# A change to a kernel

A Trainium2 kernel in raw Bass. Each change is traced through the code before it is run; then its result is given, and at the end why.

## The inputs

From the reference program:

~~~python
D_MODEL = 2048
BATCH = 1
SEQ = 256
DEPTH = 1
MOBA_HEADS = 8
MOBA_HEAD_DIM = 128
MOBA_WIDTH = MOBA_HEADS * MOBA_HEAD_DIM
MOBA_BLOCK = 256
MOBA_TOPK = 3
MOBA_Q_CHUNK = 64
PARTIAL_ROPE_DIM = MOBA_HEAD_DIM // 4
MLA_HEADS = 8
MLA_NOPE_DIM = 128
MLA_ROPE_DIM = 64
MLA_V_DIM = 128
MLA_Q_RANK = 512
MLA_KV_RANK = 256
MLA_WIDTH = MLA_HEADS * MLA_V_DIM
MLA_Q_BLOCK = 128
ROPE_THETA = 500000.0
D_FF = -(-8 * D_MODEL // (3 * 256)) * 256
EPS = 1e-6
N_BRANCHES = 2
IN_SIZES = (MOBA_WIDTH, MOBA_WIDTH, MOBA_WIDTH, MLA_Q_RANK, MLA_KV_RANK, MLA_ROPE_DIM, N_BRANCHES * D_MODEL)
IN_COLS = sum(IN_SIZES)
GLA_HEADS = 4
GLA_DK = 128
GLA_DV = 256
GLA_RANK = 16
GLA_TAU = 16.0
GLA_CHUNK = 64
DIFF_HEADS = 4
DIFF_DQK = 128
DIFF_DV = 2 * DIFF_DQK
Q_BLOCK = 128
D_FF_2 = 5632
CONV_W = 3
GLA_QK = GLA_HEADS * GLA_DK
GLA_V = GLA_HEADS * GLA_DV
DIFF_QK = DIFF_HEADS * 2 * DIFF_DQK
DIFF_V = DIFF_HEADS * DIFF_DV
MIX_WIDTH = GLA_V + DIFF_V
IN_COLS_2 = sum(IN_SPLITS)
def setup_inputs(seed=0):
    out = dict(first_inputs(seed))
    for name, value in second_inputs(seed + 1).items():
        if name != "x":
            out[name + "_2"] = value
    return out
def setup_inputs(seed=0):
    import zlib
    import numpy as np
    out = dict(_drawn_inputs(seed))
    spreads = {}
    factors = {'attn_norm': 5.311,
     'q_norm': 8.0,
     'kv_norm': 8.0,
     'b_alpha_2': 2.754,
     'lambda_q1_2': 8.0,
     'conv_b_2': 4.983,
     'ffn_norm': 8.0}
    for name, (base, spread) in spreads.items():
        noise = np.random.default_rng([zlib.crc32(name.encode()), seed]).standard_normal(out[name].shape)
        drawn = base * np.exp(spread * noise) if base else spread * noise
        out[name] = __import__('jax').numpy.asarray(drawn.astype(out[name].dtype))
    for name, factor in factors.items():
        out[name] = (out[name] * factor).astype(out[name].dtype)
    return out
~~~

## The kernel

This version passes the check below. Parts that the changes do not touch are left out, as marked.

~~~python
from contextlib import ExitStack
import numpy as np
import concourse.bass as bass
from concourse import mybir
F32 = mybir.dt.float32
F32R = mybir.dt.float32r
I32 = mybir.dt.int32
ALU = mybir.AluOpType
ACT = mybir.ActivationFunctionType
AX = mybir.AxisListType
ds = bass.ds
P = 128
TT = 2
T = P * TT
W = 512
# ... lines 16 to 21 left out
D = 2048
KD = D // P
DT = D // W
# ... lines 25 to 70 left out
class Pair:
    def __init__(self, no, run, stage, i, nk, forms, c0, g0, t0):
        self.no, self.run, self.stage, self.i, self.nk, self.forms = no, run, stage, i, nk, forms
        self.c0, self.g0, self.t0, self.par = c0, g0, t0, t0 % 2
        self.wide = stage in ("out", "ffn", "ffn2")
    def chunk(self, k, h):
        return self.c0 + 2 * k + h
    def set(self, k):
        return self.g0 + self.forms.index(k)
# ... lines 80 to 134 left out
def two_blocks(nc, a, out):
    ctx = ExitStack()
    with ctx:
# ... lines 138 to 167 left out
        xin = at("xin", H0, [TT, D])
        hres = at("hres", H0, [TT, D])
        ct = [at("ct_hi", H0 + 1024, [6, T], F32R), at("ct_lo", H0 + 1024 + 6 * T, [6, T], F32R)]
        gates = at("gates", E0, [TT, 2 * D])
# ... lines 172 to 175 left out
        g2bc = at("g2bc", E0 + 6144, [D])
        mres = at("mres", E0, [TT, D])
        frow = at("frow", B0, [TT, D])
        gfbc = at("gfbc", A0, [D])
        gf2bc = at("gf2bc", B0 + 4096, [D])
        sqx2 = at("sqx2", A0 + 2048, [TT, D])
# ... lines 182 to 211 left out
        junk = at("junk", E0 + 1024, [TT, D])
# ... lines 213 to 249 left out
        ss_g4, ss_g, rs_g = stat(98, 8), stat(106, 2), stat(108, 2)
# ... lines 251 to 255 left out
        acc = [psum(f"acc{j}", [P, TT, W]) for j in range(2)]
        mis = [psum(f"mis{j}", [P, 4, T]) for j in range(2)]
        misf = [x[:, :, :].rearrange("p a b -> p (a b)") for x in mis]
        accf = [x[:, :, :].rearrange("p a b -> p (a b)") for x in acc]
# ... lines 260 to 263 left out
        acc_free = [sem(f"acc_free{j}") for j in range(2)]
# ... lines 265 to 282 left out
        o2_half, down2_half = sem("o2_half"), sem("down2_half")
# ... lines 284 to 292 left out
        squares = sem("squares")
# ... lines 294 to 343 left out
        fin_ok = sem("fin_ok")
        out_done = sem("out_done")
# ... lines 346 to 367 left out
        SQ = dict(x=2, c=3, h=7, f=11, x2=13, m0=17, m1=18, x3=20, g0=24, g1=25)
# ... lines 369 to 373 left out
        for run, stages_of in enumerate((("out", "ffn", "down"), ("ffn2", "down2"))):
            tile0 = PH[stages_of[0]][1]
            for stage in stages_of:
                first = F_FIRST if stage == "ffn2" else 0
                for i in range(first, dict(out=DT // 2, ffn=FT, ffn2=FT, down=DT // 2, down2=1)[stage]):
# ... lines 379 to 413 left out
            if p.wide:
                return tf[:, p.set(k) % 2], tf_raw[:, p.set(k) % 2]
            return td[:, :], td_raw[:, :]
        def gains(row, n=4):
            return [vec[:, row + q:row + q + 1] for q in range(n)]
        def stages(item):
            return 2 * (item + 1)
        def needs(c, t):
# ... lines 422 to 427 stand in the diff
            def x_half(h):
                t, j = X_HALVES[h]
                sp.dma_start(xin[:, t, j * W:(j + 1) * W], a["x"][0][t * P:(t + 1) * P, j * W:(j + 1) * W])\
                    .then_inc(x_in[h], 16)
            def load(n, c, src):
                slot = (n.start + c) % RING
                if n.low(c) >= RING:
                    sp.wait_ge(lo_ready, n.at(c - RING + 1))
                w = src.shape[2]
                sp.dma_start(raw[:, slot, :, 0:w], src).then_inc(raw_in[slot], 16)
            def tile(n, c0, w, col, k, width=W):
                for c in range(k // CK):
                    load(n, c0 + c, w[:, CK * c:CK * c + CK, ds(col, width)])
            def plain(phase, w, col, k, n_pairs):
                n0 = PH[phase][0]
                per = 2 * k // CK
                for i in pairs(sp, n_pairs):
# ... lines 445 to 456 left out
            def couple(phase, w1, w2, col1, col2, k, n_pairs):
                n0 = PH[phase][0]
                per = 2 * k // CK
                for i in pairs(sp, n_pairs):
# ... lines 461 to 471 left out
            plain("gate1", w_in, C_GATE + D, KD, 2)
            couple("branch", w_a, w_b, 0, 0, 8, DT)
            def pair_chunks(p):
                for k in range(p.nk):
                    for h in range(2):
                        c = p.chunk(k, h)
                        slot = f_slot[c]
                        if f_prev[c] is not None:
                            sp.wait_ge(f_used, f_prev[c] + 1)
                        else:
                            sp.wait_ge(lo_ready if slot < 2 else chunk_used, old_use(p, c))
                        w, col = {"out": (w_out, (2 * p.i + h) * W), "ffn": ((w_gate, w_up)[h], p.i * W), "down": (w_down, (2 * p.i + h) * W),
                                  "ffn2": (w_f2, h * DFF + p.i * W), "down2": (w_fo2, h * W)}[p.stage]
                        sp.dma_start(wf_raw[:, slot, 1, :, :], w[:, CK * k:CK * k + CK, col:col + W])\
# ... lines 486 to 488 left out
            for c in range(RING):
                slot = (PH["in2a"][0] + c) % RING
                sp.wait_ge(f_used, last_in(slot // 2))
                sp.dma_start(raw[:, slot, :, :], w_in2[:, CK * c:CK * c + CK, 0:W]).then_inc(raw_in[slot], 16)
            plain("in2a", w_in2, 0, KD, 1)
            slot = PH["ga"][0] % RING
            sp.wait_ge(lo_ready, PH["ga"][0] - RING + 1)
            sp.dma_start(raw_ga[:, slot, :, 0:GR], w_in2[:, :, C2["ga"]:C2["ga"] + GR]).then_inc(raw_in[slot], 16)
            for j, col in enumerate(BESIDE):
                tile(Count(PH["in2b"][0]), j * PH["in2b"][3], w_in2, col, KD)
            for i in pairs(sp, DT // 2):
# ... lines 500 to 504 left out
                        load(n, j * KD // CK + c, w_o2[:, row:row + CK, ds(col, W)])
            couple("ffn2", w_f2, w_f2, 0, DFF, KD, F_FIRST)
            for p in run_c:
                pair_chunks(p)
            n = Count(PH["down2"][0])
            for c in range(RING):
                slot = (n.start + c) % RING
                sp.wait_ge(f_used, last_in(slot // 2, 1))
                sp.dma_start(raw[:, slot, :, :], w_fo2[:, CK * c:CK * c + CK, 2 * W:3 * W]).then_inc(raw_in[slot], 16)
# ... lines 514 to 525 stand in the diff
                if wait:
                    pe.wait_ge(staged, stages(item))
                for kb in range(blocks):
                    for t in range(TT):
                        last = nc.tensor.transpose(mis[pair][:, kb, t * P:(t + 1) * P],
                                                   src[:, t, kb * P:(kb + 1) * P], ident[:, :])
                last.then_inc(turned, 1)
            def tile(n, c0, k, x, tile_no, par, width=W, k0=0, sides=None, hook=None, beside=None):
                for c in range(k // CK):
                    if hook and c in hook:
                        hook[c]()
                    if beside is not None:
                        beside(c)
                    if c == 0 and tile_no.low(0) >= 2:
                        pe.wait_ge(acc_free[par], tile_no.at(0))
                    if sides is not None and c % 2 == 0:
                        pe.wait_ge(side, sides + c // 2 + 1)
                    slot = (n.start + c0 + c) % RING
                    pe.wait_ge(lo_ready, n.at(c0 + c + 1))
                    for kk in range(CK):
                        kb = c * CK + kk
                        for t in range(TT):
                            xh = x[0][:, k0 + kb, t * P:(t + 1) * P]
                            xl = x[1][:, k0 + kb, t * P:(t + 1) * P]
                            o = acc[par][:, t, 0:width]
# ... lines 551 to 555 left out
            def by_token(n, c0, k, x, tile_no, par, first, halves=None, side_of=None, hook=None, half_done=None):
                last_c = k // CK - 1
                def products(c, t):
                    slot = (n.start + c0 + c) % RING
                    for kk in range(CK):
# ... lines 561 to 563 left out
                        o = acc[par][:, t, :]
# ... lines 565 to 569 left out
                def chunk(c, ts, used):
                    if c == 0 and 0 in ts and tile_no.low(0) >= 2:
                        pe.wait_ge(acc_free[par], tile_no.at(0))
                    if 0 in ts:
                        pe.wait_ge(lo_ready, n.at(c0 + c + 1))
                    for t in ts:
                        if hook and (c, t) in hook:
                            hook[(c, t)]()
# ... lines 578 to 595 left out
            def plain(phase, k, x, n_pairs, sides=None, item=None):
                n0, t0, _, per = PH[phase]
                with pe.Fori(0, n_pairs) as i:
                    n = Count(n0, i, 2 * per)
                    for j in range(2):
                        hook = None
                        if item is not None:
                            hook = {4: lambda j=j: turn(i * 2 + (item + j), stg, 0)}
                        tile(n, j * per, k, x, tiles_of(t0 + j, i, 2), (t0 + j) % 2,
                             sides=sides if j == 0 else None, hook=hook)
            def couple(phase, k, xs, n_pairs, hooks, sides=None, k0=(0, 0)):
                n0, t0, _, per = PH[phase]
                with pe.Fori(0, n_pairs) as i:
                    n = Count(n0, i, 2 * per)
                    for j in range(2):
                        tile(n, j * per, k, xs, tiles_of(t0 + j, i, 2), (t0 + j) % 2, k0=k0[j],
                             sides=sides if j == 0 else None,
                             hook={4: lambda: hooks(i)} if hooks and j == 0 else None)
            def attention_steps(g, first, head0, b, q, k, v, rope, diff, values_in=None):
                n = due(g, first, PERIOD, 0, GH)
                if n is not None:
                    if head0 + 2 * (n - 1) > 0 and n != 1:
                        pe.wait_ge(y_done, head0 + 2 * max(n - 1, 0))
                    for s in range(2):
                        for x, src in enumerate((q, k)):
# ... lines 621 to 692 left out
            def gain_vectors():
                pe.wait_ge(rows_in, 16 * 13)
                pe.wait_ge(x_side, 5)
                for j, r in enumerate((V_ROWS, 2 * KF, 2 * KF)):
# ... lines 697 to 706 left out
            def head_products(c, kk, t):
                kb, slot = c * CK + kk, (n0 + c) % RING
                xh, xl = (xa[j][:, kb, t * P:(t + 1) * P] for j in range(2))
                o = acc[t0 % 2][:, t, :]
# ... lines 711 to 745 left out
            tile(Count(n0), 0, KD, xa, tiles_of(t0), t0 % 2, width=W_CKV,
                 hook={4: lambda: turn(i0, stg, 0)})
# ... lines 748 to 758 left out
            def mla_rope():
                pe.wait_ge(roped, 2)
                for tile_no in (t0 - 2, t0 - 1):
                    pe.wait_ge(acc_free[tile_no % 2], 2 * (tile_no // 2 + 1))
# ... lines 763 to 781 left out
            for i in pairs(pe, DT):
# ... lines 783 to 789 left out
                tile(n, per, 8, xb, tiles_of(t0 + 1, i, 2), (t0 + 1) % 2, k0=8,
                     hook=None if isinstance(i, int) else {0: lambda: turn(i + (i0 - 1), stg, 0)})
# ... lines 792 to 794 left out
            def results_of(p):
                return ((acc[p.par][:, 0, :], acc[p.par][:, 1, :]),
                        (acc[1 - p.par][:, 0, :], acc[1 - p.par][:, 1, :]))
# ... lines 798 to 803 left out
            def touch(p, name, begun):
                if name in begun:
                    return False
                begun.add(name)
                first = p is runs[p.run][0]
                if name in ("c11", "c21") and not {"c11", "c21"} & (begun - {name}):
                    if first:
                        pe.wait_ge(acc_free[p.par], evictions(p.run, p.par))
                    else:
                        pe.wait_ge(tile_sum, 4 * p.no - 2)
                if name in ("c12", "c22") and not {"c12", "c22"} & (begun - {name}):
                    if first:
                        pe.wait_ge(acc_free[1 - p.par], evictions(p.run, 1 - p.par))
# ... lines 817 to 872 left out
            def plain_pair(p, k, begun, between=None):
                end = k == p.nk - 1
                for h, names in enumerate((("c11", "c21"), ("c12", "c22"))):
# ... lines 876 to 887 left out
            def strip(j):
                return hres[:, :, j * W:(j + 1) * W]
            def turn_strip2(p):
                turn(i1 + 2, strip(2), 0)
            for p in run_b:
                begun = set()
                for k in range(p.nk):
# ... lines 895 to 897 left out
                    if p is out0 and k % 2 == 0:
                        pe.wait_ge(side, i1 - DT + k // 2 + 1)
# ... lines 900 to 926 left out
            tile(Count(n0), 0, KD, xb, tiles_of(t0), t0 % 2, sides=i3,
                 hook={2: lambda: turn(i3 + 2, strip(2), 0), 3: lambda: turn(i3 + 3, strip(3), 1)})
# ... lines 929 to 945 left out
            def evicted(tile_no):
                pe.wait_ge(acc_free[tile_no % 2], 2 * (tile_no // 2 + 1))
            def gla_steps(g):
                h = due(g, GLA_FIRST, GLA_PERIOD, 0, GH)
                if h is not None:
# ... lines 951 to 959 left out
                    for x, col in enumerate((C2["gq"], C2["gk"])):
# ... lines 961 to 1025 left out
            for j in range(1, DT - 1):
                tile(Count(n0), j * per, KD, xa, tiles_of(t0 + j), (t0 + j) % 2)
            def x3_item(h):
                t, j = HALVES[h]
                if h >= 4:
                    pe.wait_ge(x3_side, h - 3)
                pe.wait_ge(x3_staged, h + 1)
                for kb in range(4):
                    last = nc.tensor.transpose(half_bank(h)[:, kb * P:(kb + 1) * P],
                                               hres[:, t, j * W + kb * P:j * W + (kb + 1) * P], ident[:, :])
                last.then_inc(x3_turned, 1)
            by_token(Count(n0), (DT - 1) * per, KD, xa, tiles_of(t0 + DT - 1), (t0 + DT - 1) % 2, RING,
                     hook={(6, 1): lambda: x3_item(0), (7, 1): lambda: x3_item(1)}, half_done=o2_half)
# ... lines 1039 to 1041 left out
                src, done = ((stg, a_turned), (stg2, b_turned))[pair]
                for kb in range(4):
                    for t in range(TT):
                        last = nc.tensor.transpose(mis[pair][:, kb, t * P:(t + 1) * P],
                                                   src[:, t, kb * P:(kb + 1) * P], ident[:, :])
                last.then_inc(done, 1)
            def turn_b(p):
                pe.wait_ge(y_ok, p.no + 1)
# ... lines 1050 to 1056 stand in the diff
            for p in run_c:
                begun = set()
                for k in range(p.nk):
                    between = None
                    if p.wide and k == p.nk - 1:
                        pe.wait_ge(x_ok, p.no + 1)
                        turn_half(p.i - 1, 0)
                        between = turn_b
# ... lines 1065 to 1082 left out
        def _(act):
# ... lines 1084 to 1093 left out
            def root(k, dst):
                act.wait_ge(var_ok, k + 1)
                nc.scalar.activation(dst, dst, ACT.Sqrt).then_inc(root_ok, 1)
            def side_hi(item, dst, kb, gain=None, pair=0, blocks=4):
                act.wait_ge(turned, item + 1)
                if gain is None:
                    for half in range(2):
                        last = nc.scalar.activation(dst[0][:, ds(kb + 2 * half, 2), :],
                                                    mis[pair][:, 2 * half:2 * half + 2, :], ACT.Copy)
                else:
                    for j in range(blocks):
                        last = nc.scalar.activation(dst[0][:, ds(kb + j, 1), :], mis[pair][:, j:j + 1, :],
                                                    ACT.Copy, scale=gain[j])
# ... lines 1107 to 1109 left out
            def ev(dst, par, scale, width=W):
                nc.scalar.activation(dst, acc[par][:, 0, 0:width], ACT.Copy, scale=scale)\
                    .then_inc(acc_free[par], 1)
            def square(src, dst, total):
                return nc.scalar.activation(dst, src, ACT.Square, accum_out=total)
            def half_hi(h, halves, dst, turned_ok, hi_ok, row):
                t, j = halves[h]
                act.wait_ge(turned_ok, h + 1)
                for q in range(4):
                    last = nc.scalar.activation(dst[0][:, 4 * j + q, t * P:(t + 1) * P],
# ... lines 1120 to 1192 left out
            def sigmoid(par, col):
                for t in range(TT):
                    nc.scalar.activation(gates[:, t, col:col + W], acc[par][:, t, :], ACT.Sigmoid,
                                         scale=rs_x[:, t:t + 1]).then_inc(acc_free[par], 1)
# ... lines 1197 to 1209 left out
            for c in range(per):
                if c == LEAD:
                    results(n, -1)
                    ev(stg[:, 0, :], t0 % 2, rs_x[:, 0:1])
                    act.wait_ge(acc_free[t0 % 2], 2 * (t0 // 2 + 1))
# ... lines 1215 to 1219 left out
            for c in range(6):
                if c == LEAD:
                    results(n, -1)
                    ev(stg[:, 0, 0:W_CKV], (tu - 1) % 2, rs_x[:, 0:1], W_CKV)
                    act.wait_ge(acc_free[(tu - 1) % 2], 2 * ((tu - 1) // 2 + 1))
# ... lines 1225 to 1248 left out
            for c in range(4 * per):
# ... lines 1250 to 1254 left out
                if c > per and c % per == LEAD:
                    results(n, c - LEAD - 1)
                    sigmoid((t0 + c // per - 1) % 2, D + (c // per - 1) * W)
# ... lines 1258 to 1265 left out
            for i in pairs(act, DT):
# ... lines 1267 to 1282 left out
            def h_squares(j):
                act.wait_ge(staged, stages(i1 + j))
                act.wait_ge(squares, SQ["c"] + j)
                for t in range(TT):
                    last = square(hres[:, t, j * W:(j + 1) * W], stg2[:, t, :], ss_h4[:, 4 * t + j:4 * t + j + 1])
# ... lines 1288 to 1315 left out
            def ff_split_hi(m, run=0):
# ... lines 1317 to 1320 left out
                for q, k in enumerate(D_RUNS[run]):
                    if k // 2 == m:
                        dst, src = (ef4, ef4_raw) if run else (ef, ef_raw)
                        nc.scalar.activation(dst[:, q, 0, :, :], src[:, q, 1, :, :], ACT.Copy).then_inc(ef_hi, 1)
# ... lines 1325 to 1343 left out
            def strip_squares(j):
                act.wait_ge(staged, stages(i3 + j))
                act.wait_ge(squares, SQ["h"] + j)
                for t in range(TT):
                    last = square(hres[:, t, j * W:(j + 1) * W], stg2[:, t, :], ss_f4[:, 4 * t + j:4 * t + j + 1])
# ... lines 1349 to 1359 left out
            side_hi(i1 - 1, xa, 4 * (DT - 1))
# ... lines 1361 to 1459 left out
            for c in range(2 * per):
# ... lines 1461 to 1473 left out
                for t in range(TT):
                    if c == per + 1 + t:
                        act.wait_ge(x2_ok, t + 1)
                        square(hres[:, t, :], sqx2[:, t, :], ss_x2[:, t:t + 1]).then_inc(squares, 1)
# ... lines 1478 to 1520 left out
            def silu(par, col):
                for t in range(TT):
                    nc.scalar.activation(sig[:, t, col:col + W], acc[par][:, t, :], ACT.Silu,
                                         scale=rs_in2[:, t:t + 1]).then_inc(acc_free[par], 1)
# ... lines 1525 to 1567 left out
            def result_squares(par, ss4, j):
                square(acc[par][:, 0, :], stg2[:, 0, :], ss4[:, j:j + 1]).then_inc(squares, 1)
                act.wait_ge(half_gained, j + 1 + (0 if ss4 is ss_m4 else DT - 1))
                square(acc[par][:, 1, :], stg2[:, 1, :], ss4[:, 4 + j:5 + j]).then_inc(acc_free[par], 1)
            def last_squares(t, par, ss4):
                square(acc[par][:, t, :], stg2[:, t, :], ss4[:, 4 * t + DT - 1:4 * t + DT]).then_inc(squares, 1)
            for j in range(DT):
                for c in range(per):
# ... lines 1576 to 1580 left out
                    if j == DT - 1 and c == LEAD + 1:
# ... lines 1582 to 1584 left out
            n5, t5 = n0 + DT * per, t0 + DT - 1
# ... lines 1586 to 1603 left out
            for c in range(2 * per):
                for h in X3_AT.get(c, ()):
                    x3_hi(h)
                if c in (6, 7):
                    act.wait_ge(x3_staged, 8)
                    t = c - 6
                    square(hres[:, t, :], mres[:, t, :], ss_x3[:, t:t + 1]).then_inc(squares, 1)
# ... lines 1611 to 1613 left out
                if c == per + LEAD:
                    results(n, per - 1)
                    for t in range(TT):
                        nc.scalar.activation(stg[:, t, :], acc[t0 % 2][:, t, :], ACT.Copy,
                                             scale=rs_x3[:, t:t + 1]).then_inc(acc_free[t0 % 2], 1)
# ... lines 1619 to 1622 left out
            def scaled(p):
                act.wait_ge(tile_sum, 4 * (p.no + 1))
                for src, dst in zip(sums_of(p), (stg, stg2)):
                    for t in range(TT):
                        last = nc.scalar.activation(dst[:, t, :], src[:, t, :], ACT.Copy, scale=rs_x3[:, t:t + 1])
# ... lines 1628 to 1705 left out
            def strip_squares2(j):
                src = (stg, stg2)[j]
                act.wait_ge(tile_sum, 4 * (e0.no + 1))
                act.wait_ge(squares, SQ["x3"] + j)
# ... lines 1710 to 1712 left out
            for j in range(2):
                for c in range(per):
# ... lines 1715 to 1718 left out
                    if c == LEAD and j > 0:
                        results(n, per - 1)
                        act.wait_ge(squares, SQ["x3"] + 2)
                        square(acc[t0 % 2][:, 0, :], dsum_d[:, 0, :], ss_g4[:, 2:3]).then_inc(squares, 1)
                        act.wait_ge(half_gained, DT)
                        square(acc[t0 % 2][:, 1, :], dsum_d[:, 1, :], ss_g4[:, 6:7]).then_inc(acc_free[t0 % 2], 1)
# ... lines 1725 to 1733 left out
        def _(dve):
# ... lines 1735 to 1741 left out
            def norm(k, ss, rs, count, after):
                if after:
                    dve.wait_ge(squares, after)
                V.tensor_scalar(rs, ss, 1.0 / count, EPS, ALU.mult, ALU.add).then_inc(var_ok, 1)
                dve.wait_ge(root_ok, k + 1)
                V.reciprocal(rs, rs).then_inc(rstd_ok, 1)
# ... lines 1748 to 1766 left out
            def ev(dst, par, scale, width=W):
                V.tensor_scalar(dst, acc[par][:, 1, 0:width], scale, None, ALU.mult).then_inc(acc_free[par], 1)
# ... lines 1769 to 1795 left out
            def half_lo(h, halves, dst, hi_ok, side_ok, row):
                t, j = halves[h]
                dve.wait_ge(hi_ok, h + 1)
                for q in range(4):
                    last = V.scalar_tensor_tensor(dst[1][:, 4 * j + q, t * P:(t + 1) * P],
                                                  half_bank(h)[:, q * P:(q + 1) * P],
                                                  vec[:, row + 4 * j + q:row + 4 * j + q + 1],
                                                  dst[0][:, 4 * j + q, t * P:(t + 1) * P].bitcast(F32),
# ... lines 1804 to 1812 left out
            for i in pairs(dve, 3):
                n = Count(n0, i, 2 * per)
                for j in range(2):
                    for c in range(per):
# ... lines 1817 to 1821 left out
                        if isinstance(i, int) and j == 1 and c == 2:
                            norm(0, ss_x, rs_x, D, SQ["x"])
# ... lines 1824 to 1836 left out
            def rotate(x, t, heads, half, step):
# ... lines 1838 to 1845 left out
                chain.step(V.tensor_tensor(x2, b[2], b[3], ALU.add))
            def attention_steps(g, first, head0, b, scale, bias, out, diff):
# ... lines 1848 to 1853 left out
                if n is not None:
                    for s in range(2):
# ... lines 1856 to 1859 left out
                        chain.step(V.scalar_tensor_tensor(p[:, :], misf[s][:, W:W + 384], scale, bias[:, :],
                                                          ALU.mult, ALU.add))
# ... lines 1862 to 1868 left out
                for s in range(2):
# ... lines 1870 to 1872 left out
                    if diff and s == 1:
# ... lines 1874 to 1876 left out
                        V.scalar_tensor_tensor(p0[:, 0:P], p[:, 0:P], rc[1][:, 0:1], p0[:, 0:P], ALU.mult, ALU.add)
                        V.scalar_tensor_tensor(p0[:, P:384], p[:, P:384], rc[1][:, 1:2], p0[:, P:384],
                                               ALU.mult, ALU.add).then_inc(head_probs, 1)
# ... lines 1880 to 1888 left out
            for c in range(5 * per):
                if c == LEAD:
                    results(n, -1)
                    ev(qkv[:, 1, 5 * W:], (t0 - 1) % 2, rs_x[:, 1:2])
                    for par in range(2):
                        dve.wait_ge(acc_free[par], 2 * ((t0 + 1 - par) // 2))
# ... lines 1895 to 1911 left out
            for c in range(6):
                if c == LEAD:
                    results(n, -1)
                    ev(stg[:, 1, 0:W_CKV], (tu - 1) % 2, rs_x[:, 1:2], W_CKV)
                    dve.wait_ge(squares, SQ["c"])
                    chain.mark(V.tensor_scalar(rs_c[:, 0:2], ss_c[:, 0:2], 1.0 / QR, EPS, ALU.mult, ALU.add))
                    V.tensor_scalar(rs_c[:, 2:4], ss_c[:, 2:4], 1.0 / KVR, EPS, ALU.mult, ALU.add).then_inc(var_ok, 1)
# ... lines 1919 to 1955 left out
            def gated(par, dst, col):
                for t in range(TT):
                    V.tensor_tensor(dst[:, t, :], acc[par][:, t, :], gates[:, t, ds(col, W)], ALU.mult)\
                        .then_inc(acc_free[par], 1)
            def mix(tile_b, col, between=None):
# ... lines 1961 to 1964 left out
                dve.wait_ge(acc_free[par], tile_b.at(2))
                V.tensor_tensor(stg[:, :, :], stg[:, :, :], stg2[:, :, :], ALU.add).then_inc(staged, 2)
            even = t0 - t0 % 2
            odd = (t0 + 1) - (t0 + 1) % 2
            for i in pairs(dve, DT):
                n = Count(n0, i, 2 * per)
                first = isinstance(i, int)
                for c in range(2 * per):
                    if first:
                        mla_steps(4 * KD // CK + c)
                    if c == LEAD and not first:
                        results(n, -1)
                        mix(Count(odd - 2, i, 2), i * W + (D - W))
                    if not first and c == 7:
                        side_lo(i + (i0 - 1), xa, i * 4 - 4)
                    if c == 7:
                        if first:
                            for par in range(2):
                                dve.wait_ge(acc_free[par], 2 * ((t0 + 1 - par) // 2))
# ... lines 1984 to 1987 left out
            def x_forms(stage, q):
# ... lines 1989 to 1992 left out
                chain.step(V.tensor_tensor(tmp, x[0][:, 2 * k:2 * k + 2, :].bitcast(F32),
                                           x[1][:, 2 * k:2 * k + 2, :].bitcast(F32), ALU.add))
# ... lines 1995 to 2006 left out
            def sums(p, k):
# ... lines 2008 to 2018 left out
                V.tensor_tensor(f1, b11, b12, ALU.add).then_inc(t1_ok, 1)
                V.tensor_tensor(b12, b12, b22, ALU.add).then_inc(t3_ok, 1)
                yield
                dve.wait_ge(t1_ok, g + 1)
                V.tensor_tensor(f2, f1, b22, ALU.add).then_inc(t2_ok, 1)
                dve.wait_ge(t2_ok, g + 1)
                V.tensor_tensor(f4, f2, b21, ALU.add).then_inc(t4_ok, 1)
# ... lines 2026 to 2043 left out
            def middle(p):
# ... lines 2045 to 2048 left out
                V.tensor_tensor(du[:, 1, :], misf[0][:, W:2 * W], us[:, 0, :], ALU.add).then_inc(x_ok, 1)
                V.tensor_tensor(us[:, 0, :], misf[1][:, 0:W], us[:, 0, :], ALU.add).then_inc(u_ok, 1)
            def middle_end(p):
                du, us = sums_of(p)
                dve.wait_ge(x_ok, p.no + 1)
                V.tensor_tensor(us[:, 1, :], misf[1][:, 0:W], du[:, 1, :], ALU.add).then_inc(y_ok, 1)
            def finish(p):
# ... lines 2056 to 2058 left out
                if not p.forms:
                    for t in range(TT):
                        V.tensor_copy(du[:, t, :], acc[p.par][:, t, :]).then_inc(tile_sum, 1)
                    return
                dve.wait_ge(y_ok, p.no + 1)
                V.tensor_tensor(out[:, 0, :], acc[p.par][:, 0, :], du[:, 0, :], ALU.add).then_inc(tile_sum, 1)
                V.tensor_tensor(out[:, 1, :], acc[p.par][:, 1, :], du[:, 1, :], ALU.subtract).then_inc(tile_sum, 1)
            def finish_up(p):
# ... lines 2067 to 2069 left out
                if not p.forms:
                    for t in range(TT):
                        V.tensor_copy(us[:, t, :], acc[1 - p.par][:, t, :]).then_inc(tile_sum, 1)
                    return
                for t in range(TT):
                    V.tensor_tensor(out[:, t, :], acc[1 - p.par][:, t, :], us[:, t, :], ALU.add).then_inc(tile_sum, 1)
# ... lines 2076 to 2081 left out
            def new_strip(p, h):
                x, j = sums_of(p)[h], 2 * p.i + h
                dve.wait_ge(tile_sum, 4 * p.no + 2 * h + 2)
                for t in range(TT):
                    V.tensor_tensor(hres[:, t, j * W:(j + 1) * W], hres[:, t, j * W:(j + 1) * W], x[:, t, :], ALU.add)\
                        .then_inc(staged, 1)
            def ff_forms(m, run=0):
                for q, k in enumerate(D_RUNS[run]):
# ... lines 2090 to 2101 left out
            def ff_split_lo(m, run=0):
# ... lines 2103 to 2105 left out
                for q, k in enumerate(D_RUNS[run]):
                    if k // 2 == m:
                        dve.wait_ge(ef_hi, len(D_S) * run + q + 1)
                        dst, src = (ef4, ef4_raw) if run else (ef, ef_raw)
                        V.tensor_tensor(dst[:, q, 1, :, :], src[:, q, 1, :, :], dst[:, q, 0, :, :].bitcast(F32),
# ... lines 2111 to 2134 left out
            mix(Count(odd + 2 * (DT - 1)), D + (DT - 1) * W, lambda: f_lo_of(out0, 0, 1))
# ... lines 2136 to 2141 left out
            side_lo(i1 - 1, xa, 4 * (DT - 1))
# ... lines 2143 to 2195 left out
            norm4(2, ss_h4, ss_h, rs_h, SQ["h"])
# ... lines 2197 to 2259 left out
            for c in range(2 * per):
# ... lines 2261 to 2274 left out
                if c == 7:
                    norm4(3, ss_f4, ss_f, rs_f, SQ["f"])
                for t in range(TT):
                    if c == per + t:
                        dve.wait_ge(gbc_in, 16)
                        dve.wait_ge(staged, stages(i3 + DT - 1))
                        V.scalar_tensor_tensor(hres[:, t, :], hres[:, t, :], rs_f[:, t:t + 1],
                                               gfbc[:, :], ALU.mult, ALU.mult).then_inc(x2_ok, 1)
                if c == per + 4:
                    dve.wait_ge(squares, SQ["x2"])
                    V.tensor_scalar(rs_x2, ss_x2, 1.0 / D, EPS, ALU.mult, ALU.add).then_inc(var_ok, 1)
# ... lines 2286 to 2298 left out
            def gla_steps(g):
# ... lines 2300 to 2305 left out
                if h is not None:
                    dve.wait_ge(gl_turned, h + 1)
                    V.tensor_scalar(g_z[:, :], misf[0][:, W:W + T], vec[:, V_BAL + h:V_BAL + h + 1], None, ALU.add)\
                        .then_inc(gl_z, 1)
                h = due(g, GLA_FIRST, GLA_PERIOD, 4, GH)
                if h is not None:
# ... lines 2312 to 2315 left out
                    chain.step(V.tensor_tensor_scan(g_b[:, :], g_chunk[:, :], g_z[:, :], 0.0, ALU.mult, ALU.add))
# ... lines 2317 to 2337 left out
                    V.tensor_scalar(x7[:, 3, :], b[:, 3, :], b[:, 2, 63:64], None, ALU.add).then_inc(gl_dec, 1)
                for part in range(2):
                    h = due(g, GLA_FIRST, GLA_PERIOD, 6 + part, GH)
                    if h is not None:
                        dve.wait_ge(gl_exp, 2 * h + part + 1)
                        dve.wait_ge(gl_qk, h + 1)
                        for lv in range(4 * part, 4 * part + 4):
# ... lines 2345 to 2349 left out
                        if part:
# ... lines 2351 to 2353 left out
                if h is not None:
# ... lines 2355 to 2360 left out
                    chain.step(V.tensor_reduce(g_at[:, 0, :], g_m[:, :, :].rearrange("p l i -> p i l"), AX.X, ALU.add))
                h = due(g, GLA_FIRST, GLA_PERIOD, 11, GH)
                if h is not None:
                    dve.wait_ge(gl_lev, 2 * h + 2)
                    chain.step(V.tensor_tensor(gm, misf[1], levels, ALU.mult))
                    V.tensor_reduce(g_at[:, 1, :], g_m[:, :, :].rearrange("p l i -> p i l"), AX.X, ALU.add)\
# ... lines 2367 to 2384 left out
            for j in range(NB):
                for c in range(per):
# ... lines 2387 to 2395 left out
                    if j == 4 and c == 0:
                        dve.wait_ge(lam_in, 64)
                        chain.step(V.tensor_tensor(lamj[:, :, :], lamr[:, 0:2, :], lamr[:, 2:4, :], ALU.mult))
                        V.tensor_reduce(lam2, lamj[:, :, :], AX.X, ALU.add).then_inc(lam_sum, 1)
                    if j == 4 and c == 4:
                        dve.wait_ge(lam_exp, 1)
                        chain.step(V.tensor_tensor(lam, lam2[:, 0:1], lam2[:, 1:2], ALU.subtract))
                        chain.step(V.tensor_scalar(lam, lam, LAMBDA_INIT, None, ALU.add))
# ... lines 2404 to 2414 left out
                    if g == 76:
                        dve.wait_ge(acc_free[(t0 + NB - 2) % 2], 2 * ((t0 + NB - 2) // 2 + 1))
# ... lines 2417 to 2421 left out
            def last_heads(c):
# ... lines 2423 to 2428 left out
                if c == 3:
                    last_tile = PH["o2"][1] - 1
                    dve.wait_ge(acc_free[last_tile % 2], 2 * (last_tile // 2 + 1))
                    strip_o(3)
                if c == 4:
                    side_lo(i4 + 2, xa, 8, gains(V_DIF, 2) * 2, 0)
                if c == 6:
                    side_lo(i4 + 3, xa, 12, gains(V_GLA, 2) * 2, 1)
            n0, t0, i5, per = PH["o2"]
            def gained(dst, tile_no, gain, squared):
                par = tile_no % 2
# ... lines 2440 to 2451 stand in the diff
            for j in range(DT):
                for c in range(per):
                    if j == 0:
                        last_heads(c)
                    if c == LEAD and j > 0:
                        results(Count(n0), j * per - 1)
                        dve.wait_ge(gbc_in, 32)
                        gained(mres[:, :, (j - 1) * W:j * W], t0 + j - 1, g2bc[:, (j - 1) * W:j * W],
                               SQ["x2"] + j)
                    if j:
                        split(Count(n0), j * per + c)
            t_last = t0 + DT - 1
            n0, t0, i6, per = PH["ffn2"]
            def strip_x3(h):
                t, j = HALVES[h]
                x = hres[:, t, j * W:(j + 1) * W]
                V.scalar_tensor_tensor(x, mres[:, t, j * W:(j + 1) * W], rs_m[:, t:t + 1], x, ALU.mult, ALU.add)\
# ... lines 2469 to 2473 left out
            last_gained(0, mres[:, :, (DT - 1) * W:], t_last, g2bc[:, (DT - 1) * W:], 8, ss_m4, ss_m, rs_m, SQ["m0"])
# ... lines 2475 to 2482 left out
            last_gained(1, mres[:, :, (DT - 1) * W:], t_last, g2bc[:, (DT - 1) * W:], 9, ss_m4, ss_m, rs_m, SQ["m1"])
# ... lines 2484 to 2491 left out
            for c in range(2 * per):
                for h in X3_AT.get(c, ()):
                    x3_lo(h)
                if c == 9:
                    norm(10, ss_x3, rs_x3, D, SQ["x3"])
# ... lines 2497 to 2502 left out
            def taps(m, shift):
                dve.wait_ge(conv_tap, m + 1)
                for q in range(4):
                    kb = 4 * m + q
                    x = ff_raw[:, kb, shift:T]
                    last = V.scalar_tensor_tensor(x, a_sb[:, q, 0:T - shift],
                                                  vec[:, V_CW + (2 - shift) * KF + kb:V_CW + (2 - shift) * KF + kb + 1],
                                                  x, ALU.mult, ALU.add)
# ... lines 2511 to 2523 left out
            for t in range(TT):
                V.tensor_scalar(stg2[:, t, :], acc[(t0 + 1) % 2][:, t, :], rs_x3[:, t:t + 1], None, ALU.mult)\
                    .then_inc(acc_free[(t0 + 1) % 2], 1)
# ... lines 2527 to 2599 left out
            def strip_gained(j):
# ... lines 2601 to 2603 left out
                for t in range(TT):
                    V.tensor_tensor(frow[:, t, j * W:(j + 1) * W], src[:, t, :], gf2bc[:, j * W:(j + 1) * W], ALU.mult)
            for j in range(2):
                for c in range(per):
# ... lines 2608 to 2613 left out
                        strip_gained((c - 8) // 2)
                    if c == LEAD and j > 0:
                        results(n, per - 1)
                        gained(frow[:, :, 2 * W:3 * W], t1, gf2bc[:, 2 * W:3 * W], SQ["x3"] + DT - 1)
                    split(n, j * per + c)
            for t in range(TT):
                if t == 0:
                    dve.wait_ge(down2_half, 1)
# ... lines 2622 to 2632 stand in the diff
            G_ = nc.gpsimd
            def select(out, pattern, base, mult, compare, fill):
                return G_.affine_select(out=out, in_=out, compare_op=compare, fill=fill, base=base,
                                        pattern=pattern, channel_multiplier=mult)
            G_.memset(ident[:, :], 0.0).then_inc(ident_ok, 1)
            pool.wait_ge(ident_ok, 1)
            select(ident[:, :], [[-1, P]], 0, 1, ALU.not_equal, 1.0).then_inc(ident_ok, 1)
            for row, name, n in ((V_Q, "q_norm", 4), (V_KV, "kv_norm", 2),
# ... lines 2641 to 2659 left out
            def rotate(x, t, heads, half, step, outs):
# ... lines 2661 to 2667 left out
                for y in outs:
                    chain.mark(G_.tensor_tensor(y[:, :, 0:half], b[0], b[1], ALU.subtract))
                    chain.mark(G_.tensor_tensor(y[:, :, half:2 * half], b[2], b[3], ALU.add))
# ... lines 2671 to 2673 left out
            pool.wait_ge(squares, SQ["c"])
# ... lines 2675 to 2678 left out
            for j in range(3):
                pool.wait_ge(acc_free[(tu + j) % 2], 2 * ((tu + j) // 2 + 1))
# ... lines 2681 to 2685 left out
            pool.dma_start(hres[:, :, :], a["x"][0].rearrange("(t p) n -> p t n", p=P)).then_inc(res_in, 16)
            pool.wait_ge(f_used, F_END)
            pool.dma_start(gfbc[:, :], a["final_norm"].partition_broadcast(P)).then_inc(gbc_in, 16)
            for k, name in enumerate(("lambda_q1_2", "lambda_q2_2", "lambda_k1_2", "lambda_k2_2")):
# ... lines 2690 to 2721 left out
def kernel(**inputs):
# ... lines 2723 to 2729 left out
    out = nc.dram_tensor("out", (1, T, D), F32, kind="ExternalOutput").ap()
# ... lines 2731 to 2733 left out
~~~

## The check

Each version is built for the chip and then run in the instruction-level simulator with its race detector on. The run must end, and the outputs must be finite and agree with the reference within bounds. A version can fail by a data race, a semaphore race, a deadlock, NaN or inf, wrong values, a read of memory that it has not written, or a refusal by the build. The simulator fills memory that was never written with NaN and refuses most reads of bytes that still belong to an earlier tile. The race detector takes semaphore waits and drains, with what follows from them, as order. Queue order serves between TensorE's matmuls and transposes, except in the row-tile case below; on another engine it does not order a compute instruction's write after an earlier compute instruction's read, whatever the distance. It also counts as data races, when nothing orders them, two engines on one PSUM bank and 32-partition quadrant, reads included; two matmuls from different row tiles of one tiling mode into one bank and quadrant; and two Pool instructions in which different Q7 cores both read or both write the same 16 partitions, the cores being counted from each operand's start partition. A wait on an engine's compute instruction covers its earlier compute instructions. Most reads of SBUF or PSUM bytes last written under another tensor's name are refused, padding included.

## Change 1, to the kernel above

~~~diff
--- before.py
+++ after.py
@@ -422,6 +422,8 @@
             if c < RING:
                 return HALVES.index((t, c // 2)) + 1
             return HALVES.index((1, c // 2)) + 1
+        finals = [(t, j * W, (j + 1) * W) for t in range(TT) for j in range(DT)][:-1]
+        finals += [(TT - 1, D - W, D - W // 2), (TT - 1, D - W // 2, D)]
         block = ctx.enter_context(nc.Block())
         @block.sync
         def _(sp):
@@ -514,12 +516,10 @@
             for c in range(RING, KF // CK):
                 load(n, c, w_fo2[:, CK * c:CK * c + CK, 2 * W:3 * W])
             tile(n, KF // CK, w_fo2, 3 * W, KF)
-            for t in range(TT):
-                for j in range(DT):
-                    sp.wait_ge(fin_ok, DT * t + j + 1)
-                    sp.dma_start(out[0, t * P:(t + 1) * P, j * W:(j + 1) * W],
-                                 frow[:, t, j * W:(j + 1) * W]).then_inc(out_done, 16)
-            sp.wait_ge(out_done, 16 * DT * TT)
+            for q, (t, c0, c1) in enumerate(finals):
+                sp.wait_ge(fin_ok, q + 1)
+                sp.dma_start(out[0, t * P:(t + 1) * P, c0:c1], frow[:, t, c0:c1]).then_inc(out_done, 16)
+            sp.wait_ge(out_done, 16 * len(finals))
         @block.tensor
         def _(pe):
             def turn(item, src, pair, blocks=4, wait=True):
@@ -1050,7 +1050,7 @@
                 turn_half(p.i - 1, 1)
             n0, t0, _, per = PH["ffn2"]
             by_token(Count(n0), 0, KD, xb, tiles_of(t0), t0 % 2, 0, side_of=x3_side,
-                     hook={(2, 0): lambda: x3_item(2), (3, 0): lambda: x3_item(3),
+                     hook={(3, 0): lambda: x3_item(2), (0, 1): lambda: x3_item(3),
                            (1, 1): lambda: x3_item(4), (2, 1): lambda: x3_item(5),
                            (3, 1): lambda: (x3_item(6), x3_item(7))})
             tile(Count(n0), per, KD, xb, tiles_of(t0 + 1), (t0 + 1) % 2)
@@ -2440,12 +2440,15 @@
                 V.tensor_tensor(dst[:, 1, :], acc[par][:, 1, :], gain, ALU.mult).then_inc(half_gained, 1)
                 dve.wait_ge(squares, squared)
                 V.tensor_tensor(dst[:, 0, :], acc[par][:, 0, :], gain, ALU.mult).then_inc(acc_free[par], 1)
-            def last_gained(t, dst, tile_no, gain, k, ss4, ss, rs, squared):
+            def last_gained(t, dst, tile_no, gain, k, ss4, ss, rs, squared, ahead=False):
                 par = tile_no % 2
+                if ahead:
+                    V.tensor_tensor(dst[:, t, :], acc[par][:, t, :], gain, ALU.mult).then_inc(acc_free[par], 1)
                 dve.wait_ge(squares, squared)
                 chain.step(V.tensor_reduce(ss[:, t:t + 1], ss4[:, 4 * t:4 * t + 4], AX.X, ALU.add))
                 V.tensor_scalar(rs[:, t:t + 1], ss[:, t:t + 1], 1.0 / D, EPS, ALU.mult, ALU.add).then_inc(var_ok, 1)
-                V.tensor_tensor(dst[:, t, :], acc[par][:, t, :], gain, ALU.mult).then_inc(acc_free[par], 1)
+                if not ahead:
+                    V.tensor_tensor(dst[:, t, :], acc[par][:, t, :], gain, ALU.mult).then_inc(acc_free[par], 1)
                 dve.wait_ge(root_ok, k + 1)
                 V.reciprocal(rs[:, t:t + 1], rs[:, t:t + 1]).then_inc(rstd_ok, 1)
                 dve.wait_ge(rstd_ok, k + 1)
@@ -2622,11 +2625,12 @@
                 else:
                     results(n, 2 * per - 1)
                 last_gained(t, frow[:, :, (DT - 1) * W:], t1 + 1, gf2bc[:, (DT - 1) * W:], 11 + t,
-                            ss_g4, ss_g, rs_g, SQ["g0"] + t)
-                for j in range(DT):
-                    x = frow[:, t, j * W:(j + 1) * W]
-                    V.scalar_tensor_tensor(x, x, rs_g[:, t:t + 1], hres[:, t, j * W:(j + 1) * W], ALU.mult, ALU.add)\
-                        .then_inc(fin_ok, 1)
+                            ss_g4, ss_g, rs_g, SQ["g0"] + t, ahead=True)
+                for part, c0, c1 in finals:
+                    if part == t:
+                        x = frow[:, t, c0:c1]
+                        V.scalar_tensor_tensor(x, x, rs_g[:, t:t + 1], hres[:, t, c0:c1], ALU.mult, ALU.add)\
+                            .then_inc(fin_ok, 1)
         @block.gpsimd
         def _(pool):
             chain = Chain(pool, pool_chain)
~~~

### Trace

1. The diff, hunk by hunk.
   - `finals` is a new Python list of (t, c0, c1): seven strips of W = 512, then two of 256.
   - The sync queue's output loop walks `finals`, with `fin_ok`, `frow`, `out` and `out_done`.
   - In the "ffn2" `by_token` hooks, `x3_item(2)` moves from (2, 0) to (3, 0), and `x3_item(3)` from (3, 0) to (0, 1).
   - `last_gained` gains `ahead`. When true, the multiply from `acc[par][:, t, :]` precedes the `squares` wait.
   - The last DVE loop passes `ahead=True` and walks `finals`.

2. Does `finals` cover the output once? With TT = 2, DT = 4 and D = 2048, the full list has 8 entries. `[:-1]` drops (1, 1536, 2048), and (1, 1536, 1792) and (1, 1792, 2048) replace it. That makes 9 entries: q = 0..3 on t = 0 and q = 4..8 on t = 1. Every column is written once.

3. Do the `fin_ok` counts match? DVE goes through t = 0 first and increments 1..4, then t = 1 and increments 5..9, in list order. At q = 0 the sync queue waits for 1, at q = 4 for 5, and at q = 8 for 9. Each DMA therefore reads the slice whose increment it awaited. The final `sp.wait_ge(out_done, 16 * len(finals))` is 144 = 9 × 16, the full count of nine DMAs. This hunk closes.

4. Are the 256-wide operands legal? `frow[:, 1, 1536:1792]` and its `hres` counterpart are both SBUF fp32, starting at partition 0. `rs_g[:, 1:2]` is a [P, 1] scalar. The bytes come from `last_gained`, which covers columns 1536..2047 of `frow` under that same name. This closes.

5. Can the moved transposes starve their consumers? KD = 16, and `c // 2` in `needs` maps two chunks to one strip, so CK = 2. `needs` separates t for c < RING and asks for (1, c // 2) beyond it. This suits an order of t = 0 on the early chunks, then t = 1 on them, then both t together. HALVES is not printed.
   - The old hooks put items 0 and 1 in the preceding tile, items 2 and 3 before (0, 1), and item 4 only at (1, 1).
   - Those positions fit t = 1 strips 0 and 1 being items 2 and 3, with first uses at (0, 1) and (2, 1).
   - Under that order, item 2 at (3, 0) still precedes (0, 1), and item 3 at (0, 1) precedes (2, 1).

6. Could item 2 wait on itself through the splits? `chunk` runs `pe.wait_ge(lo_ready, n.at(c0 + c + 1))` before the hook when 0 is in ts. Item 2 now follows the readiness of chunk 3 rather than chunk 2. Where ACT and DVE handle that item is not printed. If it came before the split of chunk 3, a cycle would follow; the printed lines do not show that. Item 3 at (0, 1) gains no `lo_ready` wait, because only t = 1 is in ts there. This remains open but unsupported.

7. Bank reuse for the moved transposes: `x3_item(4)` waits for `x3_side >= 1` and stays at (1, 1), after items 2 and 3. Items keep the order 0..7 on TensorE, so `x3_turned` counts still name the same items. Nothing printed breaks here.

8. Now the `ahead` multiply. `acc` is `psum(f"acc{j}", [P, TT, W])`. Each t occupies 512 fp32 = 2048 bytes per partition, and the Trainium skill's PSUM page gives a bank exactly that size. So `acc[par][:, t, :]` is a single bank across all four quadrants. The new instruction is `V.tensor_tensor(dst[:, t, :], acc[par][:, t, :], gain, ALU.mult)`, a DVE read of that whole bank. `gain` is `gf2bc[:, 1536:2048]` in SBUF, so the operands themselves are legal: one PSUM input.

9. Who else reads that bank then? ACT's helper is `square(acc[par][:, t, :], stg2[:, t, :], ss4[...]).then_inc(squares, 1)` in `last_squares`. Its call for this tile falls in omitted lines, so the counts must identify it.
   - `SQ["x3"]` = 20. `strip_squares2` for j = 0, 1 awaits 20 and 21, leading to 22.
   - The j > 0 branch awaits `SQ["x3"] + 2` = 22 and makes 23.
   - `SQ["g0"]` = 24 and `SQ["g1"]` = 25 are therefore the next two increments, one for each t of the last tile.
   - The `ss_g4` columns agree: 2 and 6 are filled for strip 2, and `4 * t + DT - 1`, giving 3 and 7, is what `last_squares` fills.
   
   So ACT squares both halves of this last accumulator, and those increments are what DVE awaits at 24 and 25.

10. Is there an order between the two reads? Before the change, DVE went through `dve.wait_ge(squares, squared)` first, so ACT's read had completed. Now the multiply comes first.
    - At t = 0, the printed preceding wait is `dve.wait_ge(down2_half, 1)`, a semaphore whose counterpart `o2_half` is given to `by_token` as `half_done` in the analogous "o2" call. It reports TensorE progress, not ACT's square.
    - At t = 1, `results(n, 2 * per - 1)` stands before. The previous iteration's waits for ACT's increments were `squares` at 24 and `root_ok` at 12. Neither covers increment 25, unless ACT issued the t = 1 square before the root for k = 11.
    
    At t = 0 nothing printed makes DVE follow ACT's increment 24.

11. Could the reverse order hold, with ACT waiting on DVE? The only increment on the moved multiply is `acc_free[par]`. In the passing version that increment came after DVE's wait on `squares` 24. If ACT's increment 24 had waited on it, the two would have waited on each other for ever. No ACT hunk exists, so ACT gained no such wait. The reads are unordered in both directions.

12. Are two reads harmless? They are not. The PSUM page states that a ScalarE read and a VectorE read on one bank and quadrant collide, even reads against reads, and the check counts that as a data race. At t = 0 both engines become eligible once the half tile is done, so overlap is natural too. The later `squares` wait comes after the offending read and does not protect it.

13. Weighing. The output split closes by its counts. The moved hooks leave only a doubt on lines that are not printed. The early DVE read of `acc[par][:, 0, :]` against ACT's `square` on the same bank has no order on any schedule, and the race detector should report it. The forecast is a PSUM bank conflict in the final tile.

Verdict before the run: it fails with a data race (chance of passing: 4 in 100).

### Result

The version failed with a data race.

~~~text
PsumBankConflict: PSUM bank conflict (core 0): Activation READ(acc0) and the earlier DVE READ(acc0) both use PSUM bank 0, partitions 0-31, and nothing orders them: the earlier instruction is DVE instruction #2359 and engine Activation is only synchronized with DVE instructions through #2358.
Prior Instruction I-22175 : DVE TensorTensor wait:S[down2_half]>=1 out=[dt.float32@frow_85_set+1536:[[4096, 128], [1, 512]]] in=[dt.float32@acc0_set:[[1024, 128], [1, 512]], dt.float32@gf2bc_87_set+1536:[[2048, 128], [1, 512]]] op=AluOpType.mult  update:S[acc_free0]++1
Current Instruction I-17596 : ACT Activation wait:S[down2_half]>=1 out=[dt.float32@stg2_96_set:[[1024, 128], [1, 512]], dt.float32@small_110_set+101:[[256, 128], [1, 1]]] in=[dt.float32@acc0_set:[[1024, 128], [1, 512]], 0, 1, 0] func=ActivationFunctionType.Square  update:S[squares]++1
~~~

## Trying a fix

Steps 8 to 12 found it. DVE #2359, the `ahead` multiply, and ACT's `Square` both read `acc0`, bank 0, each after only `down2_half` >= 1. The multiply can return behind the `squares` wait; there it still precedes the `root_ok` wait, and both t are cured.

~~~diff
--- before.py
+++ after.py
@@ -2441,13 +2441,10 @@
                 dve.wait_ge(squares, squared)
                 V.tensor_tensor(dst[:, 0, :], acc[par][:, 0, :], gain, ALU.mult).then_inc(acc_free[par], 1)
-            def last_gained(t, dst, tile_no, gain, k, ss4, ss, rs, squared, ahead=False):
+            def last_gained(t, dst, tile_no, gain, k, ss4, ss, rs, squared):
                 par = tile_no % 2
-                if ahead:
-                    V.tensor_tensor(dst[:, t, :], acc[par][:, t, :], gain, ALU.mult).then_inc(acc_free[par], 1)
                 dve.wait_ge(squares, squared)
                 chain.step(V.tensor_reduce(ss[:, t:t + 1], ss4[:, 4 * t:4 * t + 4], AX.X, ALU.add))
                 V.tensor_scalar(rs[:, t:t + 1], ss[:, t:t + 1], 1.0 / D, EPS, ALU.mult, ALU.add).then_inc(var_ok, 1)
-                if not ahead:
-                    V.tensor_tensor(dst[:, t, :], acc[par][:, t, :], gain, ALU.mult).then_inc(acc_free[par], 1)
+                V.tensor_tensor(dst[:, t, :], acc[par][:, t, :], gain, ALU.mult).then_inc(acc_free[par], 1)
                 dve.wait_ge(root_ok, k + 1)
                 V.reciprocal(rs[:, t:t + 1], rs[:, t:t + 1]).then_inc(rstd_ok, 1)
@@ -2626,5 +2623,5 @@
                     results(n, 2 * per - 1)
                 last_gained(t, frow[:, :, (DT - 1) * W:], t1 + 1, gf2bc[:, (DT - 1) * W:], 11 + t,
-                            ss_g4, ss_g, rs_g, SQ["g0"] + t, ahead=True)
+                            ss_g4, ss_g, rs_g, SQ["g0"] + t)
                 for part, c0, c1 in finals:
                     if part == t:
~~~

The waits for `squares` at 24 and 25 again put ACT's read of each half before DVE's, as in the passing kernel, and no count changes. The nine `finals` entries, nine `fin_ok` increments and 144 of `out_done` still agree. The remaining risk is the moved `x3_item` hooks, which rest on lines that are not printed; the run came as far as the last tile with them, so a deadlock there is unlikely. Chance of passing: 93 in 100.

The patched version passed the check.

The run confirms that this patch ends the fault in the simulator (not run on a chip), and it cures it: DVE's read follows ACT's again. It gives up the early multiply, so `ahead` is gone, while `finals` and the moved `x3_item` hooks stay; neither was tested alone. That the wait for 25 covers ACT's square at t = 1 rests on a left-out `last_squares` call, and the message named only t = 0.

## Why change 1 failed

The deciding rule comes from the check and from the Trainium skill's PSUM page: a ScalarE read and a VectorE read of one bank and quadrant at the same time collide, although neither writes. Before the change, `dve.wait_ge(squares, squared)` kept the two reads apart, since the increment it awaits comes from ACT's square itself.

The page reports `PSUM_COLLISION` and mostly wrong data for colliding readers, measured on trn2. A chip is therefore exposed whenever the two reads overlap, which their release by one event makes likely (not run).

The trace in hindsight. The trace's forecast was right. Steps 9, 10 and 12 decided it and hold: step 9 inferred ACT's square from the `SQ` counts although its call is left out, and step 10 found no wait at t = 0 that orders DVE's multiply after it. Step 11's argument that ACT could not wait on this multiply holds too. Step 6's doubt about the moved `x3_item` hooks is settled for the simulator, since the patched version keeps them and passes. The t = 1 pair in step 10 is not named by the message and was not separately run; the patch moves that read back as well.

To carry over. When a PSUM read is moved ahead of a semaphore wait, check whether that wait was also what kept another engine's access to the same bank and quadrant apart; two reads released by one event are not ordered against each other, so they can collide on a chip and the check counts them as a race.
